# One decoder layer with attention, convolution, cross-attention and gated feed-forward

A Trainium2 kernel in raw Bass, and a series of changes to it. Each change is traced through the code, then its result is given.

The kernel runs 256 tokens of width 2048 through attention with a convolution branch, cross-attention and a gated feed-forward part. Weights stream through four ring slots: the scalar engine casts each to `whi` and raises `hi_ready`, the vector engine forms the remainder `wlo` and raises `lo_ready`, and the tensor engine sums three products per tile in PSUM. Activations are transposed in units through PSUM banks 6, 7 and 1, copied to a high buffer (`ahi` for units 8 to 15) by the scalar engine (`unit_hi`) and reduced to a low one (`alo` for those units) by the vector engine (`unit_lo`). In the feed-forward chunks, three quads of steps use sums of activation blocks ("S forms") made from `araw` into `asum` and signalled by `s_made`, with high and low copies signalled by `s_hi` and `s_lo`. All order between engines, and most order within one, rests on hand-written semaphore counts.

## The inputs

The reference program's inputs, by name, type and shape:

~~~text
x: float32 [1, 256, 2048]
mem: float32 [1, 256, 2048]
positions: int32 [1, 256]
g_mix: float32 [1, 2048]
w_in: float32 [1, 2048, 6144]
w_conv: float32 [1, 3, 1024]
b_conv: float32 [1, 1024]
g_attn_out: float32 [1, 1024]
g_conv_out: float32 [1, 1024]
w_out: float32 [1, 2048, 2048]
g_xattn: float32 [1, 2048]
g_mem: float32 [1, 2048]
w_xq: float32 [1, 2048, 512]
w_xkv: float32 [1, 2048, 1024]
w_xo: float32 [1, 512, 2048]
g_ffn: float32 [1, 2048]
w_gate: float32 [1, 2048, 5632]
w_up: float32 [1, 2048, 5632]
w_down: float32 [1, 5632, 2048]
g_final: float32 [2048]
~~~

## The kernel

This version passes the check below. Parts that the changes do not touch are left out, as marked.

~~~python
from contextlib import ExitStack
import numpy as np
import concourse.bass as bass
from concourse import mybir
D = 2048
SEQ = 256
P = 128
TT = SEQ // P
NH = 8
HD = 128
AW = NH * HD
CW = D - AW
CB = CW // HD
NXH = 4
XW = NXH * HD
FF = -(-(8 * D) // (3 * 256)) * 256
EPS = 1e-6
SCALE = HD ** -0.5
GC = 512
KS = 2
KD = D // P
SPG = KD // KS
RING = 4
LEAD = 2
G_V = 0
G_QK = G_V + AW // GC
G_C = G_QK + 2 * AW // GC
G_X = G_C + 2 * CW // GC
G_KX = G_X + CW // GC
G_OUT = G_KX + XW // GC
G_XQ = G_OUT + D // GC
G_VX = G_XQ + XW // GC
G_XO = G_VX + XW // GC
G_FF = G_XO + D // GC
NFC = FF // GC
G_DN = G_FF + 2 * NFC
J_XO = G_XO * SPG
SXO = XW // (KS * P)
J_FF = J_XO + SXO * (D // GC)
J_DN = J_FF + 2 * NFC * SPG
SDN = FF // (KS * P)
STEPS = J_DN + SDN * (D // GC)
QUADS = 3
QUAD_PARTS = 4
QUAD_AT = (3, 9, 14)
CHUNK_RAW = 2 * SPG
CHUNK = CHUNK_RAW + QUADS * (QUAD_PARTS - 2)
GATE_STEPS = {0: 3, 1: 4, 2: 5, 7: 6, 8: 7}
UP_STEPS = {13: 3, 18: 4, 19: 5, 20: 6, 21: 7}
RAW_DONE = (1, 2, 3, None, 6, 8, 9, None, 12, 14, None, 17, 19, 20, 21, 22)
SUMMED = {3: 3, 7: 6, 10: 9}
V_DN = J_FF + NFC * CHUNK
EXTRA = V_DN - J_DN
VSTEPS = STEPS + EXTRA
UNITS_AT, P1_AT, COMBINED, SILU_AT = 2, 17, 18, 21
PAIR = 2
C_MIX, C_XATTN, C_MEM, C_FFN = 0, KD, 2 * KD, 3 * KD
C_ATTN = 4 * KD
C_CONV = C_ATTN + NH
C_WC = C_CONV + CB
C_BC = C_WC + 3 * CB
NPAR = C_BC + CB
U_H2, U_H3, U_FF = 0, SPG, 2 * SPG
CONV_START = {(G_X + 1) * SPG + 4 + 2 * b: b for b in range(CB)}
CONV_BANKS = (6, 7, 4, 5)
X_LOAD, X_SQUARES, FIRST_OUT = 3, (9, 11), 13
MEM_LOAD, MEM_SQUARES = 13, (20, 22)
ANGLES, TABLES = (11, 12, 13, 14, 15), 18
LINE = 512
ACT_PIECES, DVE_PIECES = ((0, 384), (384, 768)), ((768, 1408), (1408, 2048))
MASKED = -3.0e38
ROUND = 1.5 * 2.0 ** 23
SPLIT = 2.0 ** 11
WARM = 13
PAIRED = 3
V_STEPS = ([(g, s) for s in range(PAIRED) for g in range(2)] +
           [(g, s) for g in range(2) for s in range(PAIRED, SPG)])
X_AT = {V_STEPS.index((0, s)): s for s in range(1, SPG)}
V0_END = V_STEPS.index((0, SPG - 1)) + 1
def two_pi_parts():
    parts, rest = [], 2.0 * np.pi
    for _ in range(4):
        unit = 2.0 ** (np.floor(np.log2(abs(rest))) - 11)
        parts.append(float(np.round(rest / unit) * unit))
        rest -= parts[-1]
    return parts
def build(nc, stream, x, xT, mem, memT, params, pos, inv_freq, g_final, out):
    f32, f32r, i32 = mybir.dt.float32, mybir.dt.float32r, mybir.dt.int32
    ALU, ACT, AX = mybir.AluOpType, mybir.ActivationFunctionType, mybir.AxisListType
    ds = bass.ds
    ctx = ExitStack()
    with ctx:
        top = nc.sbuf_base if isinstance(nc.sbuf_base, int) else nc.sbuf_base()
        place = [-(-top // 64) * 64]
        def sb(name, shape, dt=f32, at=None):
            size = 4 * int(np.prod(shape[1:]))
            spot = place if at is None else at
            line = LINE if size >= LINE else 64
            where = -(-spot[0] // line) * line
            spot[0] = where + -(-size // 64) * 64
            return nc.alloc_sbuf_tensor_at(name, shape, dt, offset=where)
        def next_line():
            place[0] = -(-place[0] // LINE) * LINE
            return place[0]
        def sem(name):
            return ctx.enter_context(nc.semaphore(name))
# ... lines 107 to 196 left out
        ps = ctx.enter_context(nc.psum_tensor("ps", [P, 8, GC], f32))
# ... lines 198 to 229 left out
        conv_spread = sem("conv_spread")
        conv_norm, conv_hi, merged_conv = sem("conv_norm"), sem("conv_hi"), sem("merged_conv")
        pad_ready = sem("pad_ready")
        q2_T, q2T_ready = sem("q2_T"), [sem("q2T_by_act"), sem("q2T_by_dve")]
        xs_ready, xmax, xneg, xexp = sem("xs_ready"), sem("xmax"), sem("xneg"), sem("xexp")
        xrec, xnorm, xp_T = sem("xrec"), sem("xnorm"), sem("xp_T")
        xpT_ready = [sem("xpT_by_act"), sem("xpT_by_dve")]
        xo_ready, xo_hi, xo_lo = sem("xo_ready"), sem("xo_hi"), sem("xo_lo")
        part_ready, fsum_ready, fvar_ready, frstd_ready = (
            sem(n) for n in ("part_ready", "fsum_ready", "fvar_ready", "frstd_ready"))
        added = sem("added")
        s_sums, s_made, s_hi, s_lo = (sem(n) for n in ("s_sums", "s_made", "s_hi", "s_lo"))
        w_sums, combined, silu_ready, up_sums = (sem(n) for n in ("w_sums", "combined", "silu_ready", "up_sums"))
        p1_copied = sem("p1_copied")
        gained = [sem("gained0"), sem("gained1")]
        final_ready, stored = [sem("final_by_act"), sem("final_by_dve")], sem("stored")
        early_sum, last_squares = sem("early_sum"), sem("last_squares")
        block = ctx.enter_context(nc.Block())
        def conv_blocks(j, later):
            return [CONV_START[j - later]] if j - later in CONV_START else []
        def tile_pair(buf, j):
            return buf[:, j % RING, :]
        def loaded_by(j, it):
            return 16 * (j // RING + 1) + it * (16 // RING)
        def await_out(eng, g, gi=0):
            eng.wait_ge(evacuated[g % 2], gi + (g // 2 + 1))
        def gain(col):
            return par[:, ds(col, 1)]
        def unit_bank(u):
            return 6 if u % 2 == 0 else 7 if u < U_FF - 1 else 1
        def chunk_place(c, p):
            c, p = c + p // CHUNK, p % CHUNK
            v = J_FF + c * CHUNK + p
            for n, at in enumerate(QUAD_AT):
                if at <= p < at + QUAD_PARTS:
                    return v, J_FF + c * CHUNK_RAW + at - 2 * n, QUADS * c + n, p - at
            before = sum(p >= at + QUAD_PARTS for at in QUAD_AT)
            return v, J_FF + c * CHUNK_RAW + p - 2 * before, None, None
        @block.sync
        def _(sp):
# ... lines 270 to 286 left out
            with sp.Fori(0, NFC) as ci:
                for n in range(CHUNK_RAW):
                    done = RAW_DONE[n - RING]
                    if done is None:
                        sp.wait_ge(w_sums, ci * (3 * QUADS) + SUMMED[n - RING])
                    else:
                        sp.wait_ge(lo_ready, ci * CHUNK + (J_FF + done - (CHUNK if n < RING else 0)))
# ... lines 294 to 304 left out
        def _(pool):
# ... lines 306 to 316 left out
            def root(n):
                pool.wait_ge(var_ready, n + 1)
                nc.gpsimd.tensor_tensor(rstd[:, n, :], vpe[:, n, :], mhalf[:], ALU.pow).then_inc(rstd_ready, 1)
            def rope(h, parity):
# ... lines 321 to 326 left out
                dst = qkr[:, parity]
                nc.gpsimd.tensor_tensor(dst[:, :, :, 0:HD // 2], rtmp[:, 0], rtmp[:, 1], ALU.subtract).then_inc(rope_done, 1)
                nc.gpsimd.tensor_tensor(dst[:, :, :, HD // 2:HD], rtmp[:, 2], rtmp[:, 3], ALU.add).then_inc(rope_done, 1)
            def head_root(h):
                pool.wait_ge(o_var, h + 1)
                nc.gpsimd.tensor_tensor(orstd, ovar, mhalf[:], ALU.pow).then_inc(o_rstd, 1)
# ... lines 333 to 347 left out
            for j in range((G_X + 1) * SPG, G_XQ * SPG):
# ... lines 349 to 351 left out
                for b in conv_blocks(j, 5):
                    pool.wait_ge(conv_hi, b + 1)
                    nc.gpsimd.tensor_tensor(alo[:, NH + b, :], cy[:, b % 4, :], ahi[:, NH + b, :].bitcast(f32),
                                            ALU.subtract).then_inc(merged_conv, 1)
            root(2)
            root(3)
# ... lines 358 to 361 left out
        def _(pe):
            def tile_product(j, n, k, hi, lo, t, parity, start, stop):
                bank = ps[:, 2 * parity + t, :]
                w_h, w_l = (tile_pair(b, j)[:, n * GC:(n + 1) * GC] for b in (whi, wlo))
                a_h, a_l = (b[:, k, t * P:(t + 1) * P] for b in (hi, lo))
                nc.tensor.matmul(bank, lhsT=a_h, rhs=w_h, start=start, stop=False)
                nc.tensor.matmul(bank, lhsT=a_h, rhs=w_l, start=False, stop=False)
                return nc.tensor.matmul(bank, lhsT=a_l, rhs=w_h, start=False, stop=stop)
# ... lines 370 to 379 left out
            def bank_free(g, gi=0):
                if g >= 2:
                    pe.wait_ge(evacuated[g % 2], gi + (g // 2))
            def group_step(g, s, hi, lo, it=0, gi=0, n_steps=SPG, j0=None):
                j = (g * SPG if j0 is None else j0) + s
                if s == 0:
                    bank_free(g, gi)
                step(j, it, KS * s, hi, lo, g % 2, s == 0, s == n_steps - 1)
            def unit(u, src, k):
                bank = ps[:, unit_bank(u), :].rearrange("p (k t) -> p k t", k=KS)
                for n in range(KS):
                    for t in range(TT):
                        done = nc.tensor.transpose(bank[:, n, t * P:(t + 1) * P],
                                                   src[:, t, (k + n) * P:(k + n + 1) * P], ident[:])
                done.then_inc(unit_T, 1)
# ... lines 395 to 469 left out
            def conv_sums(b):
                pe.wait_ge(conv_sq, b + 1)
                for t in range(TT):
                    done = nc.tensor.matmul(ps[:, CONV_BANKS[b % 4], SEQ + t:SEQ + t + 1],
                                            lhsT=csq[:, b % 4, t * P:(t + 1) * P], rhs=ones[:, 0:1], start=True, stop=True)
                done.then_inc(conv_ss, 1)
            def conv_spreading(b):
                pe.wait_ge(conv_root, b + 1)
                for t in range(TT):
                    done = nc.tensor.transpose(ps[:, CONV_BANKS[b % 4], t * P:(t + 1) * P],
                                               crstd[:, b, t:t + 1].to_broadcast([P, P]), ident[:])
                done.then_inc(conv_spread, 1)
            def conv_beside(j):
                for b in conv_blocks(j, 4):
                    conv_spreading(b)
                for b in conv_blocks(j, 2):
                    conv_sums(b)
                for b in conv_blocks(j, 0):
                    conv_front(b)
# ... lines 489 to 559 left out
                    if m == 0:
                        pe.wait_ge(xpT_ready[h % 2], h // 2 + 1)
                    done = nc.tensor.matmul(ps[:, 4 + h, 0:SEQ], lhsT=vx[:, m, h * HD:(h + 1) * HD], rhs=xpT[:, h, m, :],
                                            start=m == 0, stop=m == TT - 1)
                    if m == TT - 1:
                        done.then_inc(xo_ready, 1)
            for g in range(G_XO, G_FF):
                for s in range(SXO):
                    if g > G_XO and s == 1:
                        await_out(pe, g - 1)
                        for u in (2 * (g - G_XO - 1), 2 * (g - G_XO - 1) + 1):
                            pe.wait_ge(unit_lo, U_H3 + u - 1)
                            unit(U_H3 + u, res, KS * u)
                    if g == G_XO:
                        pe.wait_ge(xo_lo, KS * (s + 1))
                    group_step(g, s, oxhi, oxlo, n_steps=SXO, j0=J_XO + SXO * (g - G_XO))
            gate_banks = [2 * (G_FF % 2) + t for t in range(TT)]
            up_banks = [2 * ((G_FF + 1) % 2) + t for t in range(TT)]
            def product(bank, a, w, start, stop):
                nc.tensor.matmul(ps[:, bank, :], lhsT=a[0], rhs=w[0], start=start, stop=False)
                nc.tensor.matmul(ps[:, bank, :], lhsT=a[0], rhs=w[1], start=False, stop=False)
                return nc.tensor.matmul(ps[:, bank, :], lhsT=a[1], rhs=w[0], start=False, stop=stop)
            def quad_part(c, ci, n, part):
                v = J_FF + c * CHUNK + QUAD_AT[n] + part
                opens, closes = n == 0, n == QUADS - 1
                left, right = ([b[:, v % RING, half * GC:(half + 1) * GC] for b in (whi, wlo)] for half in range(2))
                def a_block(t, k):
                    return [b[:, KS * n + k, t * P:(t + 1) * P] for b in (ahi, alo)]
                def s_form(f):
                    if f == 0:
                        return [b[:, KS * n, P:2 * P] for b in (ahi, alo)]
                    return [b[:, f - 1, n, :] for b in (sfh, sfl)]
# ... lines 592 to 608 left out
            def quad(c, ci, n):
                if n == 0:
                    bank_free(G_FF + 2 * c + 1, ci)
                    if c == 0:
                        pe.wait_ge(s_lo, 1)
                        pe.wait_ge(unit_lo, U_FF - 2)
                for part in range(QUAD_PARTS):
                    quad_part(c, ci, n, part)
            def chunk(c, ci=0):
                for p in range(CHUNK):
                    if c == 0 and p == 1:
                        await_out(pe, G_FF - 1)
                        for u in (SPG - 2, SPG - 1):
                            pe.wait_ge(unit_lo, U_H3 + u - 1)
                            unit(U_H3 + u, res, KS * u)
                    if c > 0 and p == UNITS_AT:
# ... lines 625 to 627 left out
                    if p in GATE_STEPS:
# ... lines 629 to 631 left out
                        if c == 0:
                            pe.wait_ge(unit_lo, U_H3 + s + 1)
                        step(v, ci * CHUNK, KS * s, ahi, alo, G_FF % 2, p == 0, False)
                    if p in QUAD_AT:
# ... lines 636 to 641 left out
            def ffn_unit(n, ci):
                await_out(pe, G_FF + 1 + 2 * (n // 2), ci)
                pe.wait_ge(unit_lo, ci * 2 + (U_FF + n - 1))
                unit(U_FF + n, fact, KS * (n % 2))
# ... lines 646 to 650 left out
                def down_step(s, token_tiles=range(TT)):
                    step(V_DN + g * SDN + s, 0, KS * s, fhi, flo, (G_DN + g) % 2, s == 0, s == SDN - 1, token_tiles)
# ... lines 653 to 664 left out
        def _(act):
# ... lines 666 to 669 left out
            def cast(j, it=0):
                if isinstance(it, int) and it + j >= VSTEPS:
                    return
                r = j - EXTRA if j >= V_DN else j
                act.wait_ge(w_loaded[r % RING], loaded_by(r, it))
                if j >= RING:
                    act.wait_ge(step_used, it + (j - RING + 1))
                nc.scalar.activation(tile_pair(whi, j), tile_pair(raw, r), ACT.Copy).then_inc(hi_ready, 1)
            def unit(u, k, col, hi, ui=0, uk=0):
                act.wait_ge(unit_T, ui + (u + 1))
                bank = ps[:, unit_bank(u), :].rearrange("p (k t) -> p k t", k=KS)
                if col is None:
                    done = nc.scalar.activation(hi[:, ds(uk + k, KS), :], bank, ACT.Copy)
                else:
                    if U_H3 <= u < U_H3 + QUADS:
                        for n in range(KS):
                            nc.scalar.activation(araw[:, u - U_H3, n], bank[:, n, :].rearrange("p (t m) -> p t m", t=TT),
                                                 ACT.Copy, scale=gain(col + k + n))
                    for n in range(KS):
                        done = nc.scalar.activation(hi[:, k + n, :], bank[:, n, :], ACT.Copy, scale=gain(col + k + n))
                done.then_inc(unit_hi, 1)
            def token_squares(n, t, src, junk):
                if n or t:
                    act.wait_ge(squares, TT * n + t)
                nc.scalar.activation(junk, src[:, t, :], ACT.Square, accum_out=ssq[:, n, t:t + 1]).then_inc(squares, 1)
            def sum_squares(n, src, junk):
                for t in range(TT):
                    token_squares(n, t, src, junk)
            def evacuate(g, end, dst, scale, gi=0, steps=0, func=ACT.Copy):
                act.wait_ge(tile0_done, gi * 2 + (g + 1))
                for t in range(TT):
                    if t:
                        act.wait_ge(step_used, steps + end)
                    done = nc.scalar.activation(dst(t), ps[:, 2 * (g % 2) + t, :], func, scale=scale(t))
                done.then_inc(evacuated[g % 2], 1)
            def untransposed(k, src, col, hi, signal):
                for n in range(KS):
                    done = nc.scalar.activation(hi[:, k + n, :], src[:, n, :], ACT.Copy, scale=gain(col + k + n))
                done.then_inc(signal, 1)
            def mem_tiles(s):
                return mT[s // 4][:, KS * (s % 4):KS * (s % 4 + 1), :]
            def project(g, i=0):
                evacuate(g, SPG * (g + 1) if g > G_V else V0_END, lambda t: proj[:, t, ds(i * (2 * GC) + (g - G_V) * GC, GC)],
                         lambda t: rstd[:, 0, t:t + 1], gi=i, steps=i * (2 * SPG))
            side_banks = ps[:, 4:8, :].rearrange("p b n -> p (b n)")
            act.wait_ge(par_loaded, 16)
            act.wait_ge(first_x_loaded, 16)
            nc.scalar.activation(bhi[:, 0, :], stage[:, 0, :], ACT.Copy, scale=gain(C_MIX)).then_inc(first_x_hi, 1)
            act.wait_ge(second_w_loaded, 16)
            nc.scalar.activation(whi[:, 1, 0:GC], raw[:, 1, 0:GC], ACT.Copy).then_inc(second_hi, 1)
            act.wait_ge(xT_loaded[0], 16)
            nc.scalar.activation(bhi[:, 1, :], stage[:, 1, :], ACT.Copy, scale=gain(C_MIX + 1)).then_inc(x_hi, 1)
            act.wait_ge(w_loaded[0], 16)
            nc.scalar.activation(whi[:, 0, GC:KS * GC], raw[:, 0, GC:KS * GC], ACT.Copy).then_inc(hi_ready, 1)
            act.wait_ge(w_loaded[1], 16)
            nc.scalar.activation(whi[:, 1, GC:KS * GC], raw[:, 1, GC:KS * GC], ACT.Copy).then_inc(hi_ready, 1)
            act.dma_start(posi[:], pos).then_inc(pos_loaded, 16)
            act.dma_start(invf[:], inv_freq).then_inc(pos_loaded, 16)
            for j in range((G_QK + 1) * SPG + 3):
                g, s = divmod(j, SPG)
                if j + LEAD in X_AT:
                    k = KS * X_AT[j + LEAD]
                    act.wait_ge(xT_loaded[X_AT[j + LEAD]], 16)
                    untransposed(k, stage[:, k:k + KS, :], C_MIX, bhi, x_hi)
                cast(j + LEAD)
# ... lines 735 to 761 left out
            def head(h, r):
                if r == 0:
                    act.wait_ge(qk_T, h + 1)
                    act.wait_ge(scores_ready, h + 0)
                    nc.scalar.activation(qkT[:].rearrange("p a b -> p (a b)"), ps[:, 4, :], ACT.Copy).then_inc(qkT_ready, 1)
                if r == 3:
                    act.wait_ge(negmax_ready, h + 1)
# ... lines 769 to 780 left out
                if r == 7:
                    act.wait_ge(o_T, h + 1)
                    nc.scalar.activation(ahi[:, ds(h, 1), :].rearrange("p a b -> p (a b)"), ps[:, 5, 2 * P:4 * P],
                                         ACT.Copy, scale=gain(C_ATTN + h)).then_inc(merged_hi, 1)
            def head_pair(i):
                for n in range(2):
# ... lines 787 to 795 left out
            def conv_in(b):
# ... lines 797 to 805 left out
                nc.scalar.activation(cy[:, b % 4, :], u, ACT.Identity, bias=gain(C_BC + b),
                                     scale=gain(C_WC + 2 * CB + b)).then_inc(conv_u, 1)
            def conv_square(b):
                act.wait_ge(conv_y, b + 1)
                if b >= 4:
                    act.wait_ge(conv_ss, b - 3)
                nc.scalar.activation(csq[:, b % 4, :], cy[:, b % 4, :], ACT.Square).then_inc(conv_sq, 1)
            def conv_out(b):
                act.wait_ge(conv_norm, b + 1)
                nc.scalar.activation(ahi[:, NH + b, :], cy[:, b % 4, :], ACT.Copy).then_inc(conv_hi, 1)
            act.wait_ge(pv_ready, NH)
            for h in range(2):
                act.dma_start(mT[h], memT[:, h * KD // 2:(h + 1) * KD // 2, :]).then_inc(memT_loaded, 16)
            for j in range((G_X + 1) * SPG + 3, J_XO):
# ... lines 820 to 853 left out
                if g == G_VX and s == 1:
                    act.wait_ge(q2_T, 1)
                    nc.scalar.activation(q2T[:, 0:2, :].rearrange("p a b -> p (a b)"), ps[:, 6, :],
                                         ACT.Copy).then_inc(q2T_ready[0], 1)
                if g == G_VX and s in (2, 3):
                    for h in (2 * s - 4, 2 * s - 3):
# ... lines 860 to 864 left out
                if g == G_VX and s == 6:
                    for h in range(0, NXH, 2):
                        act.wait_ge(xp_T, h + 1)
                        nc.scalar.activation(xpT[:, h].rearrange("p a b -> p (a b)"), ps[:, 4 + h, :],
                                             ACT.Copy).then_inc(xpT_ready[0], 1)
            cast(J_XO + LEAD)
            act.wait_ge(tile0_done, G_VX + 1)
            nc.scalar.activation(vx[:, 0, :], ps[:, 2 * (G_VX % 2), :], ACT.Copy,
                                 scale=rstd[:, 1, 0:1]).then_inc(evacuated[G_VX % 2], 1)
            for h in range(NXH):
                act.wait_ge(xo_ready, h + 1)
                nc.scalar.activation(oxhi[:, h, :], ps[:, 4 + h, 0:SEQ], ACT.Copy).then_inc(xo_hi, 1)
            for j in range(J_XO + 1, J_FF):
                cast(j + LEAD)
                if (j - J_XO) % SXO == 1 and j - J_XO > SXO:
                    for n in range(2):
                        u = 2 * ((j - J_XO) // SXO - 1) + n
                        unit(U_H3 + u, KS * u, C_FFN, ahi)
            act.wait_ge(s_made, 1)
            nc.scalar.activation(ahi[:, 0:KS * QUADS:KS, P:2 * P], asum[:, 0], ACT.Copy)
            nc.scalar.activation(sfh[:].rearrange("p f n m -> p (f n m)"),
                                 asum[:, 1:QUAD_PARTS].rearrange("p f n m -> p (f n m)"), ACT.Copy).then_inc(s_hi, 1)
            def chunk_cast(c, p, ci=0):
                v, j, q, part = chunk_place(c, p)
                whi_here, src = whi[:, v % RING, :], tile_pair(raw, j)
                raw_it = ci * CHUNK_RAW
                if part is None or part == 0:
                    act.wait_ge(w_loaded[j % RING], loaded_by(j, raw_it))
                if part == 0:
                    act.wait_ge(w_loaded[(j + 1) % RING], loaded_by(j + 1, raw_it))
                if part in (2, 3):
                    act.wait_ge(w_sums, ci * (3 * QUADS) + (3 * q + part))
                if part in (0, 2):
                    src = tile_pair(raw, j + 1)
                if part == 3:
                    src = wsum[:]
                if part == 0:
                    whi_here, src = whi_here[:, GC:KS * GC], src[:, GC:KS * GC]
                act.wait_ge(step_used, ci * CHUNK + (v - RING + 1))
                nc.scalar.activation(whi_here, src, ACT.Copy).then_inc(hi_ready, 1)
            def p1_copy(c, ci=0):
                act.wait_ge(step_used, ci * CHUNK + (J_FF + c * CHUNK + QUAD_AT[-1] + 2))
                nc.scalar.activation(fact[:, 0, :], ps[:, 4, :], ACT.Copy).then_inc(p1_copied, 1)
            def gate(c, ci=0):
                await_out(act, G_FF + 2 * c, ci)
                if c == 0:
                    act.wait_ge(rstd_ready, 4)
                for t in range(TT):
                    done = nc.scalar.activation(silu[:, t, :], silu[:, t, :], ACT.Silu, scale=rstd[:, 3, t:t + 1])
                done.then_inc(silu_ready, 1)
            for p in range(CHUNK):
                chunk_cast(0, p + LEAD)
                if p == 2:
                    for u in (SPG - 2, SPG - 1):
                        unit(U_H3 + u, KS * u, C_FFN, ahi)
                if p == 6:
                    await_out(act, G_FF - 1)
                    token_squares(3, 0, res, junk1[:])
                if p == 8:
                    token_squares(3, 1, res, junk1[:])
                if p == P1_AT:
                    p1_copy(0)
                if p == SILU_AT:
                    gate(0)
            def gated_chunk(c, ci):
# ... lines 930 to 970 left out
            for t in range(TT):
# ... lines 972 to 982 left out
                for n, (a, b) in enumerate(ACT_PIECES):
                    nc.scalar.activation(yout[:, t, a:b], yout[:, t, a:b], ACT.Copy,
                                         scale=frstd[:, t:t + 1]).then_inc(final_ready[0], 1)
                    if n == 0:
                        continue
# ... lines 988 to 991 left out
        def _(dve):
            vec = nc.vector
            def split(j, it=0):
                if isinstance(it, int) and j >= VSTEPS:
                    return
                r = j - EXTRA if j >= V_DN else j
                dve.wait_ge(hi_ready, it + (j + 1))
                vec.tensor_tensor(tile_pair(wlo, j), tile_pair(raw, r), tile_pair(whi, j).bitcast(f32),
                                  ALU.subtract).then_inc(lo_ready, 1)
            def unit(u, k, col, hi, lo, ui=0, uk=0):
                dve.wait_ge(unit_hi, ui + (u + 1))
                bank = ps[:, unit_bank(u), :].rearrange("p (k t) -> p k t", k=KS)
                if col is None:
                    here = ds(uk + k, KS)
                    done = vec.tensor_tensor(lo[:, here, :], bank, hi[:, here, :].bitcast(f32), ALU.subtract)
                else:
                    for n in range(KS):
                        done = vec.scalar_tensor_tensor(lo[:, k + n, :], bank[:, n, :], gain(col + k + n),
                                                        hi[:, k + n, :].bitcast(f32), ALU.mult, ALU.subtract)
                done.then_inc(unit_lo, 1)
            def variance(n):
                dve.wait_ge(squares, TT * (n + 1))
                vec.tensor_scalar(vpe[:, n, :], ssq[:, n, :], 1.0 / D, EPS, ALU.mult, ALU.add).then_inc(var_ready, 1)
            def add_group(g, end):
                first = G_DN if g >= G_DN else G_XO if g >= G_XO else G_OUT
                dve.wait_ge(tile0_done, g + 1)
                for t in range(TT):
                    if t:
                        dve.wait_ge(step_used, end)
                    cols = res[:, t, (g - first) * GC:(g - first + 1) * GC]
                    done = vec.tensor_tensor(cols, ps[:, 2 * (g % 2) + t, :], cols, ALU.add)
                done.then_inc(evacuated[g % 2], 1)
            def untransposed(k, src, col, hi, lo, hi_signal, count, signal):
                dve.wait_ge(hi_signal, count)
                for n in range(KS):
                    done = vec.scalar_tensor_tensor(lo[:, k + n, :], src[:, n, :], gain(col + k + n),
                                                    hi[:, k + n, :].bitcast(f32), ALU.mult, ALU.subtract)
                done.then_inc(signal, 1)
            def mem_tiles(s):
                return mT[s // 4][:, KS * (s % 4):KS * (s % 4 + 1), :]
            chained = [0]
            def angles(piece):
                def chain(done):
                    chained[0] += 1
                    done.then_inc(table_step, 1)
                    dve.wait_ge(table_step, chained[0])
# ... lines 1038 to 1057 left out
                def turn(a, over, by):
                    chain(vec.tensor_scalar(w, a, over, by, ALU.is_gt if over > 0 else ALU.is_lt, ALU.mult))
                    chain(vec.tensor_tensor(a, a, w, ALU.add))
# ... lines 1061 to 1071 left out
            dve.wait_ge(first_w_hi, 1)
            vec.tensor_tensor(wlo[:, 0, 0:GC], raw[:, 0, 0:GC], whi[:, 0, 0:GC].bitcast(f32), ALU.subtract).then_inc(first_lo, 1)
            dve.wait_ge(par_loaded, 16)
            dve.wait_ge(first_x_hi, 1)
            vec.scalar_tensor_tensor(blo[:, 0, :], stage[:, 0, :], gain(C_MIX), bhi[:, 0, :].bitcast(f32),
                                     ALU.mult, ALU.subtract).then_inc(first_lo, 1)
            dve.wait_ge(second_hi, 1)
            vec.tensor_tensor(wlo[:, 1, 0:GC], raw[:, 1, 0:GC], whi[:, 1, 0:GC].bitcast(f32),
                              ALU.subtract).then_inc(second_lo, 1)
            dve.wait_ge(x_hi, 1)
            vec.scalar_tensor_tensor(blo[:, 1, :], stage[:, 1, :], gain(C_MIX + 1), bhi[:, 1, :].bitcast(f32),
                                     ALU.mult, ALU.subtract).then_inc(x_lo, 1)
            dve.wait_ge(hi_ready, 1)
            vec.tensor_tensor(wlo[:, 0, GC:KS * GC], raw[:, 0, GC:KS * GC], whi[:, 0, GC:KS * GC].bitcast(f32),
                              ALU.subtract).then_inc(lo_ready, 1)
            dve.wait_ge(hi_ready, 2)
            vec.tensor_tensor(wlo[:, 1, GC:KS * GC], raw[:, 1, GC:KS * GC], whi[:, 1, GC:KS * GC].bitcast(f32),
                              ALU.subtract).then_inc(lo_ready, 1)
            for j in range((G_QK + 1) * SPG + 3):
                if j + LEAD in X_AT:
# ... lines 1092 to 1100 left out
            def head(h, r):
                if r == 2:
                    dve.wait_ge(scores_ready, h + 1)
                    dve.wait_ge(probs_ready, h + 0)
                    vec.tensor_tensor(masked[:], ps[:, 4, 0:3 * P], mask[:], ALU.add).then_inc(scores_masked, 1)
                    dve.wait_ge(scores_masked, h + 1)
                    vec.reduce_max(mx[:, 0:1], masked[:, 0:P], AX.X)
# ... lines 1108 to 1114 left out
                if r == 5:
# ... lines 1116 to 1121 left out
                    dve.wait_ge(den_step, 3 * h + 3)
                    vec.tensor_scalar(ovar, rden2, 1.0 / HD, EPS, ALU.mult, ALU.add).then_inc(o_var, 1)
                if r == 6:
                    dve.wait_ge(o_rstd, h + 1)
# ... lines 1126 to 1131 left out
                if r == 7:
                    dve.wait_ge(merged_hi, h + 1)
                    here = ds(h, 1)
                    vec.scalar_tensor_tensor(alo[:, here, :].rearrange("p a b -> p (a b)"), ps[:, 5, 2 * P:4 * P],
                                             gain(C_ATTN + h), ahi[:, here, :].rearrange("p a b -> p (a b)").bitcast(f32),
                                             ALU.mult, ALU.subtract).then_inc(merged_attn, 1)
            def gated_input(n):
                g = G_X + n
# ... lines 1140 to 1149 left out
            def head_pair(i):
                for n in range(2):
                    for r in range(SPG):
                        split((G_QK + 1 + n) * SPG + 3 + r + LEAD, i * (2 * SPG))
                        if r == 5 and isinstance(i, int) and G_QK + 1 + n + 2 * i == G_X:
                            gated_input(0)
                        head(i * 2 + n, r)
# ... lines 1157 to 1160 left out
            def conv_taps(b):
                y = cy[:, b % 4, :]
                dve.wait_ge(conv_u, b + 1)
                vec.scalar_tensor_tensor(y, uT[:, b % 2, 1:1 + SEQ], gain(C_WC + CB + b), y,
                                         ALU.mult, ALU.add).then_inc(conv_tap, 1)
                dve.wait_ge(conv_tap, 2 * b + 1)
                vec.scalar_tensor_tensor(y, uT[:, b % 2, 0:SEQ], gain(C_WC + b), y, ALU.mult, ALU.add).then_inc(conv_tap, 1)
                dve.wait_ge(conv_tap, 2 * b + 2)
                vec.tensor_tensor(y, ps[:, CONV_BANKS[b % 4], SEQ:2 * SEQ], y, ALU.mult).then_inc(conv_y, 1)
            def conv_mean(b):
                dve.wait_ge(conv_ss, b + 1)
                vec.tensor_scalar(cvar[:, b, :], ps[:, CONV_BANKS[b % 4], SEQ:SEQ + TT], 1.0 / HD, EPS,
                                  ALU.mult, ALU.add).then_inc(conv_var, 1)
            def conv_scale(b):
                y = cy[:, b % 4, :]
                dve.wait_ge(conv_spread, b + 1)
                vec.scalar_tensor_tensor(y, y, gain(C_CONV + b), ps[:, CONV_BANKS[b % 4], 0:SEQ],
                                         ALU.mult, ALU.mult).then_inc(conv_norm, 1)
            dve.wait_ge(scores_ready, NH)
            vec.memset(uT[:, :, 0:2], 0.0).then_inc(pad_ready, 1)
            def x_max(h):
                dve.wait_ge(xs_ready, h + 1)
                vec.reduce_max(xmx[:, h, :], ps[:, 4 + h, :].rearrange("p (t m) -> p t m", t=TT), AX.X).then_inc(xmax, 1)
                dve.wait_ge(xmax, h + 1)
                vec.tensor_scalar(xnegm[:, h, :], xmx[:, h, :], -SCALE, None, ALU.mult).then_inc(xneg, 1)
            def x_normalise(h):
                dve.wait_ge(xexp, TT * (h + 1))
                vec.reciprocal(xrd[:, h, :], xden[:, h, :]).then_inc(xrec, 1)
                dve.wait_ge(xrec, h + 1)
                for t in range(TT):
                    vec.tensor_scalar(xp[:, h, t, :], xp[:, h, t, :], xrd[:, h, t:t + 1], None, ALU.mult).then_inc(xnorm, 1)
# ... lines 1192 to 1228 left out
                if g == G_VX and s == 6:
                    for h in range(1, NXH, 2):
                        dve.wait_ge(xp_T, h + 1)
                        vec.tensor_copy(xpT[:, h].rearrange("p a b -> p (a b)"), ps[:, 4 + h, :]).then_inc(xpT_ready[1], 1)
            split(J_XO + LEAD)
            dve.wait_ge(step_used, J_XO)
            vec.tensor_scalar(vx[:, 1, :], ps[:, 2 * (G_VX % 2) + 1, :], rstd[:, 1, 1:2], None, ALU.mult).then_inc(vx_by_dve, 1)
            for h in range(NXH):
                dve.wait_ge(xo_hi, h + 1)
                vec.tensor_tensor(oxlo[:, h, :], ps[:, 4 + h, 0:SEQ], oxhi[:, h, :].bitcast(f32),
                                  ALU.subtract).then_inc(xo_lo, 1)
            dve.wait_ge(squares, 3 * TT)
            def s_forms():
                dve.wait_ge(unit_hi, U_H3 + QUADS)
                a11, a21, a12, a22 = (araw[:, :, k, t, :] for k in range(KS) for t in range(TT))
                forms = asum
                vec.tensor_tensor(forms[:, 0], a21, a22, ALU.add).then_inc(s_sums, 1)
                vec.tensor_tensor(forms[:, 2], a21, a11, ALU.subtract)
                dve.wait_ge(s_sums, 1)
                vec.tensor_tensor(forms[:, 1], forms[:, 0], a11, ALU.subtract).then_inc(s_sums, 1)
                dve.wait_ge(s_sums, 2)
                vec.tensor_tensor(forms[:, 3], a12, forms[:, 1], ALU.subtract).then_inc(s_made, 1)
            def s_lows():
                dve.wait_ge(s_hi, 1)
                vec.tensor_tensor(alo[:, 0:KS * QUADS:KS, P:2 * P], asum[:, 0],
                                  ahi[:, 0:KS * QUADS:KS, P:2 * P].bitcast(f32), ALU.subtract)
                vec.tensor_tensor(sfl[:].rearrange("p f n m -> p (f n m)"),
                                  asum[:, 1:QUAD_PARTS].rearrange("p f n m -> p (f n m)"),
                                  sfh[:].rearrange("p f n m -> p (f n m)").bitcast(f32), ALU.subtract).then_inc(s_lo, 1)
            for j in range(J_XO + 1, J_FF):
                n = j - J_XO
                if n % SXO == 0:
                    add_group(G_XO + n // SXO - 1, j)
                split(j + LEAD)
                if n == 3 * SXO:
                    s_forms()
                if n % SXO == 1 and n > SXO:
                    for m in range(2):
                        u = 2 * (n // SXO - 1) + m
                        unit(U_H3 + u, KS * u, C_FFN, ahi, alo)
            def up(c, ci=0):
                dve.wait_ge(silu_ready, ci + (c + 1))
                dve.wait_ge(combined, ci * 4 + (4 * c + 4))
                dve.wait_ge(tile0_done, ci * 2 + (G_FF + 2 * c + 2))
                for t in range(TT):
                    if t:
                        dve.wait_ge(step_used, ci * CHUNK + (J_FF + (c + 1) * CHUNK))
                    vec.tensor_tensor(fact[:, t, :], ps[:, 2 * ((G_FF + 1) % 2) + t, :], fact[:, t, :],
                                      ALU.add).then_inc(up_sums, 1)
                    dve.wait_ge(up_sums, ci * TT + (TT * c + t + 1))
                    done = vec.scalar_tensor_tensor(fact[:, t, :], fact[:, t, :], rstd[:, 3, t:t + 1],
                                                    silu[:, t, :], ALU.mult, ALU.mult)
                done.then_inc(evacuated[(G_FF + 1) % 2], 1)
            def combine(c, ci=0):
# ... lines 1283 to 1286 left out
                dve.wait_ge(p1_copied, ci + (c + 1))
                dve.wait_ge(step_used, ci * CHUNK + (J_FF + c * CHUNK + QUAD_AT[-1] + QUAD_PARTS))
                vec.tensor_tensor(silu[:, 0, :], ps[:, gate_bank, :], uu[:, 0, :], ALU.add)
                vec.tensor_tensor(uu[:, 0, :], p6, uu[:, 0, :], ALU.add).then_inc(combined, 1)
                dve.wait_ge(combined, ci * 4 + (base + 1))
                vec.tensor_tensor(uu[:, 1, :], p7, uu[:, 0, :], ALU.add).then_inc(combined, 1)
                vec.tensor_tensor(uu[:, 0, :], p5, uu[:, 0, :], ALU.add).then_inc(combined, 1)
                dve.wait_ge(combined, ci * 4 + (base + 2))
                vec.tensor_tensor(silu[:, 1, :], ps[:, gate_bank + 1, :], uu[:, 1, :],
                                  ALU.add).then_inc(evacuated[G_FF % 2], 1)
                vec.tensor_tensor(uu[:, 1, :], p5, uu[:, 1, :], ALU.add).then_inc(combined, 1)
            def chunk_split(c, p, ci=0):
                v, j, q, part = chunk_place(c, p)
                hi_here, lo_here, src = whi[:, v % RING, :], wlo[:, v % RING, :], tile_pair(raw, j)
                if part == 0:
                    hi_here, lo_here = hi_here[:, GC:KS * GC], lo_here[:, GC:KS * GC]
                if part is not None:
                    b11_b21, b12_b22 = tile_pair(raw, j), tile_pair(raw, j + 1)
                    b11, b12, b22 = b11_b21[:, 0:GC], b12_b22[:, 0:GC], b12_b22[:, GC:KS * GC]
                    sums = ci * (3 * QUADS)
                dve.wait_ge(hi_ready, ci * CHUNK + (v + 1))
                if part == 0:
                    vec.tensor_tensor(b12, b12, b11, ALU.subtract).then_inc(w_sums, 1)
                    src = b22
                if part == 2:
                    src = b12_b22
                if part == 3:
                    src = wsum[:]
                vec.tensor_tensor(lo_here, src, hi_here.bitcast(f32), ALU.subtract).then_inc(lo_ready, 1)
                if part == 0:
                    dve.wait_ge(w_sums, sums + (3 * q + 1))
                    vec.tensor_tensor(b22, b22, b12, ALU.subtract).then_inc(w_sums, 1)
                if part == 1:
                    dve.wait_ge(w_sums, sums + (3 * q + 2))
                    if q == 0:
                        dve.wait_ge(s_lo, 1)
                    both = b11_b21.rearrange("p (h n) -> p h n", h=2)
                    vec.tensor_tensor(wsum[:].rearrange("p (h n) -> p h n", h=2), both,
                                      b22.unsqueeze(1).to_broadcast([P, 2, GC]), ALU.subtract).then_inc(w_sums, 1)
            for p in range(CHUNK):
                chunk_split(0, p + LEAD)
                if p == 0:
                    add_group(G_FF - 1, J_FF)
                    s_lows()
                if p == 3:
                    for u in (SPG - 2, SPG - 1):
                        unit(U_H3 + u, KS * u, C_FFN, ahi, alo)
                if p == 15:
                    variance(3)
                if p == COMBINED:
                    combine(0)
            def gated_chunk(c, ci):
                for p in range(CHUNK):
                    chunk_split(c, p + LEAD, ci)
                    if p == 0:
                        up(c - 1, ci)
# ... lines 1343 to 1384 left out
            dve.wait_ge(fsum_ready, TT)
            vec.tensor_scalar(fpre, fss, 1.0 / D, EPS, ALU.mult, ALU.add).then_inc(early_sum, 1)
            for t in range(TT):
                finish_group(D // GC - 1, t)
                dve.wait_ge(early_sum, 1)
                dve.wait_ge(last_squares, t + 1)
                vec.scalar_tensor_tensor(fvar[:, t:t + 1], part[:, t, D // GC - 1:D // GC], 1.0 / D, fpre[:, t:t + 1],
                                         ALU.mult, ALU.add).then_inc(fvar_ready, 1)
                dve.wait_ge(frstd_ready, t + 1)
                dve.wait_ge(gained[t], D // GC)
# ... lines 1395 to 1397 left out
def tiles(w):
    k, n = w.shape
    return w.reshape(k // (KS * P), KS, P, n // GC, GC).transpose(3, 0, 2, 1, 4).reshape(-1, P, KS * GC)
def kernel(**inputs):
# ... lines 1402 to 1421 left out
    arrays = {
# ... lines 1423 to 1429 left out
        "inv_freq": np.tile(freq, (P, 1)),
# ... lines 1431 to 1433 left out
    args = [nc.dram_tensor(n, v.shape, mybir.dt.from_np(v.dtype), kind="ExternalInput").ap() for n, v in arrays.items()]
    out = nc.dram_tensor("y_out", (SEQ, D), mybir.dt.float32, kind="ExternalOutput").ap()
# ... lines 1436 to 1439 left out
~~~

## The check

Each version is built for the chip and then run in the instruction-level simulator with its race detector on. The run must end, and the outputs must be finite and agree with the reference within bounds. A version can fail by a data race (a PSUM bank conflict among them), a semaphore race, a deadlock, NaN or inf, wrong values, a read of memory that it has not written, or a refusal by the build. The simulator fills memory that was never written with NaN and refuses most reads of bytes that still belong to an earlier tile.

## Change 1, to the kernel above

~~~diff
--- before.py
+++ after.py
@@ -239,6 +239,7 @@
             sem(n) for n in ("part_ready", "fsum_ready", "fvar_ready", "frstd_ready"))
         added = sem("added")
         s_sums, s_made, s_hi, s_lo = (sem(n) for n in ("s_sums", "s_made", "s_hi", "s_lo"))
+        araw_made = sem("araw_made")
         w_sums, combined, silu_ready, up_sums = (sem(n) for n in ("w_sums", "combined", "silu_ready", "up_sums"))
         p1_copied = sem("p1_copied")
         gained = [sem("gained0"), sem("gained1")]
@@ -569,6 +570,8 @@
                         await_out(pe, g - 1)
                         for u in (2 * (g - G_XO - 1), 2 * (g - G_XO - 1) + 1):
                             pe.wait_ge(unit_lo, U_H3 + u - 1)
+                            if 2 <= u < QUADS + 2:
+                                pe.wait_ge(araw_made, u - 1)
                             unit(U_H3 + u, res, KS * u)
                     if g == G_XO:
                         pe.wait_ge(xo_lo, KS * (s + 1))
@@ -681,13 +684,15 @@
                 if col is None:
                     done = nc.scalar.activation(hi[:, ds(uk + k, KS), :], bank, ACT.Copy)
                 else:
-                    if U_H3 <= u < U_H3 + QUADS:
-                        for n in range(KS):
-                            nc.scalar.activation(araw[:, u - U_H3, n], bank[:, n, :].rearrange("p (t m) -> p t m", t=TT),
-                                                 ACT.Copy, scale=gain(col + k + n))
                     for n in range(KS):
                         done = nc.scalar.activation(hi[:, k + n, :], bank[:, n, :], ACT.Copy, scale=gain(col + k + n))
                 done.then_inc(unit_hi, 1)
+            def raw_copy(u):
+                bank = ps[:, unit_bank(U_H3 + u), :].rearrange("p (k t) -> p k t", k=KS)
+                for n in range(KS):
+                    done = nc.scalar.activation(araw[:, u, n], bank[:, n, :].rearrange("p (t m) -> p t m", t=TT),
+                                                ACT.Copy, scale=gain(C_FFN + KS * u + n))
+                done.then_inc(araw_made, 1)
             def token_squares(n, t, src, junk):
                 if n or t:
                     act.wait_ge(squares, TT * n + t)
@@ -877,9 +882,11 @@
             for j in range(J_XO + 1, J_FF):
                 cast(j + LEAD)
                 if (j - J_XO) % SXO == 1 and j - J_XO > SXO:
-                    for n in range(2):
-                        u = 2 * ((j - J_XO) // SXO - 1) + n
+                    first_unit = 2 * ((j - J_XO) // SXO - 1)
+                    for u in (first_unit, first_unit + 1):
                         unit(U_H3 + u, KS * u, C_FFN, ahi)
+                    for u in range(first_unit, min(first_unit + 2, QUADS)):
+                        raw_copy(u)
             act.wait_ge(s_made, 1)
             nc.scalar.activation(ahi[:, 0:KS * QUADS:KS, P:2 * P], asum[:, 0], ACT.Copy)
             nc.scalar.activation(sfh[:].rearrange("p f n m -> p (f n m)"),
@@ -1239,7 +1246,7 @@
                                   ALU.subtract).then_inc(xo_lo, 1)
             dve.wait_ge(squares, 3 * TT)
             def s_forms():
-                dve.wait_ge(unit_hi, U_H3 + QUADS)
+                dve.wait_ge(araw_made, QUADS)
                 a11, a21, a12, a22 = (araw[:, :, k, t, :] for k in range(KS) for t in range(TT))
                 forms = asum
                 vec.tensor_tensor(forms[:, 0], a21, a22, ALU.add).then_inc(s_sums, 1)
~~~

The change moves the scalar engine's `araw` copies out of `unit` into `raw_copy`, run after both units' `ahi` copies and counted by a new semaphore, `araw_made`. Two things are to be checked: whether the tensor engine's transposes leave each unit's PSUM bank intact until `raw_copy` has read it, and whether the `araw_made` wait in `s_forms` covers every `araw` block it reads.

`raw_copy(u)` runs for u = 0, 1 and 2, reads banks 6, 7 and 6, and raises `araw_made` once each time. The next unit to write each bank is u + 2, and before u = 2, 3 and 4 the tensor engine waits for counts 1, 2 and 3. Each bank therefore stays intact until it is copied. `s_forms` waits for `araw_made` 3, which counts all three blocks of `araw`.

The bank has one more reader. The vector engine's `unit(U_H3, ...)` waits for `unit_hi` 9, which the scalar engine's last `ahi` copy of unit 8 raises, and then reads bank 6 for `alo`. The scalar engine goes on to unit 9 and then to `raw_copy(0)`, which reads bank 6 again after that increment. The vector engine has no `araw_made` wait there, and `raw_copy` has no `unit_lo` wait; the transposes of unit 9 ask for `unit_lo` 8, not 9.

Both engines can thus read bank 6 on all 128 partitions at once. The Trainium skill's page "PSUM — Partial Sum Buffer" counts two reads of one bank and quadrant as a collision.

Verdict: it fails with a data race.

Result: the version failed with a data race.

~~~text
PsumBankConflict: PSUM bank conflict (core 0): DVE READ(ps) and the earlier Activation READ(ps) both use PSUM bank 6, partitions 0-31, and nothing orders them: the earlier instruction is Activation instruction #376 and engine DVE is only synchronized with Activation instructions through #372. Two engines may not access one 2048-byte PSUM bank within the same 32-partition quadrant at the same time, reads included and whether or not their bytes overlap (here partitions 0-127 on Activation and 0-127 on DVE): the bank is one single-ported RAM per partition and the hardware does not arbitrate. On trn2 the NEFF runs to completion and NRT reports TRAINIUM_NC_ERROR_TYPE_PSUM_COLLISION (NRT_EXEC_COMPLETED_WITH_ERR, code 1004), a colliding read can return corrupted data and a colliding Activation or DVE write is mostly dropped; measured for every pairing of a PE write, an Activation read or write and a DVE read or write in one block, clean across quadrants and across banks. Order the two with a semaphore wait, or put them on different banks. (neuron-cc's scheduler fences such pairs, in a pass concourse does not run; Tile serializes the accesses to each PSUM bank.)
[cut]
~~~

## Change 2, to the kernel above

~~~diff
--- before.py
+++ after.py
@@ -239,6 +239,7 @@
             sem(n) for n in ("part_ready", "fsum_ready", "fvar_ready", "frstd_ready"))
         added = sem("added")
         s_sums, s_made, s_hi, s_lo = (sem(n) for n in ("s_sums", "s_made", "s_hi", "s_lo"))
+        araw_made = sem("araw_made")
         w_sums, combined, silu_ready, up_sums = (sem(n) for n in ("w_sums", "combined", "silu_ready", "up_sums"))
         p1_copied = sem("p1_copied")
         gained = [sem("gained0"), sem("gained1")]
@@ -880,10 +881,6 @@
                     for n in range(2):
                         u = 2 * ((j - J_XO) // SXO - 1) + n
                         unit(U_H3 + u, KS * u, C_FFN, ahi)
-            act.wait_ge(s_made, 1)
-            nc.scalar.activation(ahi[:, 0:KS * QUADS:KS, P:2 * P], asum[:, 0], ACT.Copy)
-            nc.scalar.activation(sfh[:].rearrange("p f n m -> p (f n m)"),
-                                 asum[:, 1:QUAD_PARTS].rearrange("p f n m -> p (f n m)"), ACT.Copy).then_inc(s_hi, 1)
             def chunk_cast(c, p, ci=0):
                 v, j, q, part = chunk_place(c, p)
                 whi_here, src = whi[:, v % RING, :], tile_pair(raw, j)
@@ -914,6 +911,11 @@
                 done.then_inc(silu_ready, 1)
             for p in range(CHUNK):
                 chunk_cast(0, p + LEAD)
+                if p == 1:
+                    act.wait_ge(s_made, 1)
+                    nc.scalar.activation(ahi[:, 0:KS * QUADS:KS, P:2 * P], asum[:, 0], ACT.Copy)
+                    nc.scalar.activation(sfh[:].rearrange("p f n m -> p (f n m)"),
+                                         asum[:, 1:QUAD_PARTS].rearrange("p f n m -> p (f n m)"), ACT.Copy).then_inc(s_hi, 1)
                 if p == 2:
                     for u in (SPG - 2, SPG - 1):
                         unit(U_H3 + u, KS * u, C_FFN, ahi)
@@ -1238,30 +1240,11 @@
                 vec.tensor_tensor(oxlo[:, h, :], ps[:, 4 + h, 0:SEQ], oxhi[:, h, :].bitcast(f32),
                                   ALU.subtract).then_inc(xo_lo, 1)
             dve.wait_ge(squares, 3 * TT)
-            def s_forms():
-                dve.wait_ge(unit_hi, U_H3 + QUADS)
-                a11, a21, a12, a22 = (araw[:, :, k, t, :] for k in range(KS) for t in range(TT))
-                forms = asum
-                vec.tensor_tensor(forms[:, 0], a21, a22, ALU.add).then_inc(s_sums, 1)
-                vec.tensor_tensor(forms[:, 2], a21, a11, ALU.subtract)
-                dve.wait_ge(s_sums, 1)
-                vec.tensor_tensor(forms[:, 1], forms[:, 0], a11, ALU.subtract).then_inc(s_sums, 1)
-                dve.wait_ge(s_sums, 2)
-                vec.tensor_tensor(forms[:, 3], a12, forms[:, 1], ALU.subtract).then_inc(s_made, 1)
-            def s_lows():
-                dve.wait_ge(s_hi, 1)
-                vec.tensor_tensor(alo[:, 0:KS * QUADS:KS, P:2 * P], asum[:, 0],
-                                  ahi[:, 0:KS * QUADS:KS, P:2 * P].bitcast(f32), ALU.subtract)
-                vec.tensor_tensor(sfl[:].rearrange("p f n m -> p (f n m)"),
-                                  asum[:, 1:QUAD_PARTS].rearrange("p f n m -> p (f n m)"),
-                                  sfh[:].rearrange("p f n m -> p (f n m)").bitcast(f32), ALU.subtract).then_inc(s_lo, 1)
             for j in range(J_XO + 1, J_FF):
+                split(j + LEAD)
                 n = j - J_XO
                 if n % SXO == 0:
                     add_group(G_XO + n // SXO - 1, j)
-                split(j + LEAD)
-                if n == 3 * SXO:
-                    s_forms()
                 if n % SXO == 1 and n > SXO:
                     for m in range(2):
                         u = 2 * (n // SXO - 1) + m
@@ -1323,11 +1306,27 @@
                     both = b11_b21.rearrange("p (h n) -> p h n", h=2)
                     vec.tensor_tensor(wsum[:].rearrange("p (h n) -> p h n", h=2), both,
                                       b22.unsqueeze(1).to_broadcast([P, 2, GC]), ALU.subtract).then_inc(w_sums, 1)
+            def s_forms():
+                a11, a21, a12, a22 = (araw[:, :, k, t, :] for k in range(KS) for t in range(TT))
+                forms = asum
+                vec.tensor_tensor(forms[:, 0], a21, a22, ALU.add).then_inc(s_sums, 1)
+                vec.tensor_tensor(forms[:, 2], a21, a11, ALU.subtract)
+                dve.wait_ge(s_sums, 1)
+                vec.tensor_tensor(forms[:, 1], forms[:, 0], a11, ALU.subtract).then_inc(s_sums, 1)
+                dve.wait_ge(s_sums, 2)
+                vec.tensor_tensor(forms[:, 3], a12, forms[:, 1], ALU.subtract).then_inc(s_made, 1)
             for p in range(CHUNK):
                 chunk_split(0, p + LEAD)
                 if p == 0:
                     add_group(G_FF - 1, J_FF)
-                    s_lows()
+                    s_forms()
+                if p == 1:
+                    dve.wait_ge(s_hi, 1)
+                    vec.tensor_tensor(alo[:, 0:KS * QUADS:KS, P:2 * P], asum[:, 0],
+                                      ahi[:, 0:KS * QUADS:KS, P:2 * P].bitcast(f32), ALU.subtract)
+                    vec.tensor_tensor(sfl[:].rearrange("p f n m -> p (f n m)"),
+                                      asum[:, 1:QUAD_PARTS].rearrange("p f n m -> p (f n m)"),
+                                      sfh[:].rearrange("p f n m -> p (f n m)").bitcast(f32), ALU.subtract).then_inc(s_lo, 1)
                 if p == 3:
                     for u in (SPG - 2, SPG - 1):
                         unit(U_H3 + u, KS * u, C_FFN, ahi, alo)
~~~

The change moves the S forms and their high and low copies into the first steps of chunk 0, drops the `unit_hi` wait from `s_forms`, and puts `split` before `add_group`. Two things are to be checked: whether earlier waits order `s_forms` after all its `araw` writes, and whether the `hi_ready`, `s_made`, `s_hi` and `s_lo` waits form no cycle.

The scalar engine's `unit` writes `araw` for units 8, 9 and 10 before each unit's `unit_hi` increment, so counts 9 to 11 cover the blocks. The vector engine's `unit` calls at n = 3, 5 and 7 wait for `unit_hi` 9 to 14. `s_forms` runs later, at `p == 0`, so its reads follow every `araw` write. The new `ahi` copies follow `s_made`, and so follow the `unit` copies of those blocks and the vector engine's reads of them.

Casts to step 161 leave `hi_ready` at 162; `chunk_cast(0, 2)` and `chunk_cast(0, 3)` make 163 and 164 before the scalar engine waits for `s_made`. The vector engine needs 163, then `add_group(22, 160)`, which asks for steps to 159, then raises `s_made`. It needs 164 before it waits for `s_hi`. `s_lo` follows, ahead of `chunk_split(0, 4)`, which waits for it.

With `split(j + LEAD)` before `add_group`, its cast asks for `step_used` j - 1, whose last step, j - 2, opens the group being drained. That step's `bank_free` asks only for the group two earlier, and the units that the scalar engine takes before the cast ask for the drain of the group one earlier, so no wait depends on itself.

Verdict: it passes the check.

Result: the version passed the check.

## Change 3, to the kernel above

~~~diff
--- before.py
+++ after.py
@@ -914,6 +914,11 @@
                 done.then_inc(silu_ready, 1)
             for p in range(CHUNK):
                 chunk_cast(0, p + LEAD)
+                if p == 1:
+                    act.wait_ge(s_made, 1)
+                    nc.scalar.activation(ahi[:, 0:KS * QUADS:KS, P:2 * P], asum[:, 0], ACT.Copy)
+                    nc.scalar.activation(sfh[:].rearrange("p f n m -> p (f n m)"),
+                                         asum[:, 1:QUAD_PARTS].rearrange("p f n m -> p (f n m)"), ACT.Copy).then_inc(s_hi, 1)
                 if p == 2:
                     for u in (SPG - 2, SPG - 1):
                         unit(U_H3 + u, KS * u, C_FFN, ahi)
~~~

The change adds, at `p == 1` of the scalar engine's chunk 0 loop, another `s_made` wait and copies of `asum` into `ahi` and `sfh`, beside those before the loop. Two things are to be checked: whether the added writes are ordered against the reads in `s_lows` and `quad_part`, and whether `asum` still holds the forms when read again.

`s_lows` waits for `s_hi` 1, raised by the `sfh` copy before the loop, and the quads wait for `s_lo` 1. The copies at `p == 1` write `ahi[:, 0:KS * QUADS:KS, P:2 * P]` a second time. Between the two writes the scalar engine waits for weight loads, for `step_used` 159 and 160, and for `s_made`, which is already 1. Steps to 159 precede the tensor engine's `s_lo` wait at step 163, and the loads wait for `lo_ready` 161 or less, raised before `s_forms`.

None of these waits follows `s_hi`, so nothing says that the first `ahi` write has landed. The Trainium skill's page "ScalarE: Activation LUTs" says back-to-back ACTIVATEs overlap. The two writes are unordered. The second is also loose against `s_lows`, but it conflicts with the first whenever it executes, wherever the vector engine stands.

`s_forms` fills `asum` once, and the first later write over its bytes, to `wsum` in `chunk_split(0, 4)`, waits for `hi_ready` 165, which the scalar engine raises after the copies at `p == 1`, so the second read finds the same forms. Both writes store equal values; the race rule is broken all the same.

Verdict: it fails with a data race.

Result: the version failed with a data race.

~~~text
RaceCondition: Single-core race (core 0)
WRITE(ahi_54) without proper synchronization with prior op WRITE(ahi_54) which is Activation instruction #393, but this WRITE is only synchronized with Activation instructions through #387.
Prior Instruction I-5309 : ACT Activation wait:S[s_made]>=1 out=[dt.float32r@ahi_54_set+128:[[4096, 128], [512, 3], [1, 128]]] in=[dt.float32@asum_115_set:[[1536, 128], [1, 384]], 0, 1, 0] func=ActivationFunctionType.Copy 
Current Instruction I-5319 : ACT Activation wait:S[s_made]>=1 out=[dt.float32r@ahi_54_set+128:[[4096, 128], [512, 3], [1, 128]]] in=[dt.float32@asum_115_set:[[1536, 128], [1, 384]], 0, 1, 0] func=ActivationFunctionType.Copy 
~~~
